# A change to a kernel

A Trainium2 kernel in Tile for eight cores. Each change is traced through the code before it is run; then its result is given, and at the end why.

## The inputs

From the reference program:

~~~python
D_MODEL = 1024
BATCH = 1
SEQ = 512
DEPTH = 1
D_MIX = D_MODEL
D_POOL = D_MIX // 2
POOL_WINDOWS = (2, 4, 8, 16)
N_POOL_GROUPS = len(POOL_WINDOWS)
POOL_GROUP = D_POOL // N_POOL_GROUPS
D_SSM = D_MIX - D_POOL
SSM_GROUP = 16
N_SSM_GROUPS = D_SSM // SSM_GROUP
SSM_STATE = 64
N_DIR = 2
DT_MIN = 0.001
DT_MAX = 0.1
N_EXPERT_GROUPS = 4
EXPERTS_PER_GROUP = 8
TOP_K_IN_GROUP = 2
D_EXPERT = D_MODEL // 4
D_PLE = 256
RMS_EPS = 1e-6
kernel_name = 'hymba_pool_s5_hmoe_block'
F32 = jnp.float32
~~~

The reference program's inputs, by name, type and shape, before any split over the cores:

~~~text
x: bfloat16 [1, 512, 1024]
p: bfloat16 [1, 1, 512, 256]
g_mix: bfloat16 [1, 1024]
w_in: bfloat16 [1, 1024, 1024]
pool_w: bfloat16 [1, 4, 128, 128]
pool_scale: bfloat16 [1, 512]
ssm_a_re: bfloat16 [1, 2, 32, 64]
ssm_a_im: bfloat16 [1, 2, 32, 64]
ssm_log_dt: bfloat16 [1, 2, 32]
ssm_b_re: bfloat16 [1, 2, 32, 64, 16]
ssm_b_im: bfloat16 [1, 2, 32, 64, 16]
ssm_c_re: bfloat16 [1, 2, 32, 16, 64]
ssm_c_im: bfloat16 [1, 2, 32, 16, 64]
ssm_d: bfloat16 [1, 512]
glu_w: bfloat16 [1, 512, 512]
glu_b: bfloat16 [1, 512]
w_out: bfloat16 [1, 1024, 1024]
g_ffn: bfloat16 [1, 1024]
router_grp_w: bfloat16 [1, 1024, 4]
router_grp_b: bfloat16 [1, 4]
router_exp_w: bfloat16 [1, 4, 1024, 8]
router_exp_b: bfloat16 [1, 4, 8]
exp_w_gate: bfloat16 [1, 4, 8, 1024, 256]
exp_w_up: bfloat16 [1, 4, 8, 1024, 256]
exp_w_down: bfloat16 [1, 4, 8, 256, 1024]
g_ple: bfloat16 [1, 1024]
ple_gate_w: bfloat16 [1, 1024, 1024]
ple_gate_b: bfloat16 [1, 1024]
ple_proj_w: bfloat16 [1, 256, 1024]
g_final: bfloat16 [1024]
~~~

## The kernel

This version passes the check below. Parts that the changes do not touch are left out, as marked.

~~~python
import math
import numpy as np
import concourse.bass as bass
from concourse import mybir
AX = ("core_a", "core_b", "hbm")
G8 = [list(range(8))]
BF = mybir.dt.bfloat16
F32 = mybir.dt.float32
U32 = mybir.dt.uint32
OP = mybir.AluOpType
AF = mybir.ActivationFunctionType
AXL = mybir.AxisListType
DBG = {}
KEEP = {"pgb", "pw", "glw", "wo", "pt", "wpp", "wpg", "hT", "VC", "rw", "rbs", "dg", "dgf", "rwb", "rbb", "xo", "gbr", "VR"}
def input_shard_spec():
    return {
        "p": (None, None, AX, None),
        "ssm_a_re": (None, None, AX, None),
        "ssm_a_im": (None, None, AX, None),
        "ssm_log_dt": (None, None, AX),
        "ssm_b_re": (None, None, AX, None, None),
        "ssm_b_im": (None, None, AX, None, None),
# ... lines 23 to 29 left out
def kernel(tc, ins, outs):
    nc = tc.nc
    V, S, P, T, SY = nc.vector, nc.scalar, nc.gpsimd, nc.tensor, nc.sync
# ... lines 33 to 41 left out
    px = px_.__enter__()
    pqs = []
    def ct(shape, dt, name):
        return cp.tile(shape, dt, name=name)
    def wt(shape, dt, name):
        return (wtp if name in KEEP or name[:2] in ("wg", "wu", "wd") else cur[0]).tile(shape, dt, name=name)
    def bank(name, shape=(128, 512), dt=F32):
        return pb.tile(list(shape), dt, name=name, tag="b")
    def quad(name, shape=(128, 4, 512), dt=F32):
        if not pqs:
            px_.__exit__(None, None, None)
            pqs.append(es.enter_context(tc.psum_pool(name="pq", bufs=1)))
        return pqs[0].tile(list(shape), dt, name=name, tag="q")
    def warm(t, n):
        for _ in range(n):
            T.matmul(t[0:64].rearrange("p a b -> p (a b)"), idb[:, 0:64], xT[:, 0, :], start=True, stop=True)
    def dbg(name, ap):
        if name in DBG:
            d = nc.dram_tensor(name, list(ap.shape), ap.dtype)
            P.dma_start(out=d[tuple(slice(None) for _ in ap.shape)], in_=ap)
    pid_sp = SY.partition_id()
    pid_p = P.partition_id()
    es.enter_context(tc.manual_schedule(engines={mybir.EngineType.PE, mybir.EngineType.Activation, mybir.EngineType.DVE, mybir.EngineType.Pool}))
    PC = wt([128, 3, 4], BF, "PC")
    S.dma_start(out=PC[:, 0, :], in_=ins["ssm_a_re"][0].rearrange("d (gp g2) n -> (g2 n) (d gp)", g2=2))
    S.dma_start(out=PC[:, 1, :], in_=ins["ssm_a_im"][0].rearrange("d (gp g2) n -> (g2 n) (d gp)", g2=2))
    ldq = ins["ssm_log_dt"][0].rearrange("d (gp g2) -> g2 (d gp)", g2=2)
    for h in range(2):
        SY.dma_start(out=PC[64 * h:64 * h + 64, 2, :], in_=ldq[h:h + 1, :].to_broadcast([64, 4]))
    VG = wt([8, 128], BF, "VG")
    S.dma_start(out=VG[:], in_=ins["g_mix"][0].rearrange("(k p) -> k p", p=128))
# ... lines 73 to 75 left out
    def ldx(i):
        SY.dma_start(out=xt[i][:], in_=ins["x"][0, 128 * i:128 * (i + 1), :])
# ... lines 78 to 85 left out
    VR = wt([48, 128], BF, "VR")
# ... lines 87 to 89 left out
    for n, k in names:
        off[n] = o
        o += k
    hs = slice(64, 128)
    zr = ct([128, 8, 64], BF, "zr")
    pzr = ct([128, 8, 64], BF, "pzr")
    VA = ct([128, 8, 512], BF, "VA")
    cr = ct([64, 8, 4], F32, "cr")
    cc_ = tc.collective(replica_groups=G8, shared_outs=[zr[:], pzr[hs], VA[:], cr[:]], sems=4)
    cc = cc_.__enter__()
    mz, mp_, mv, mc = cc.sems
    io = ct([128, 128], F32, "io")
    P.iota(io[:], pattern=[[1, 128]], base=0, channel_multiplier=-1, allow_small_or_imprecise_dtypes=True)
    mul = ct([128, 73], F32, "mul")
    P.iota(mul[:, 0:9], pattern=[[1, 9]], base=0, channel_multiplier=0, allow_small_or_imprecise_dtypes=True)
    P.iota(mul[:, 9:73], pattern=[[8, 64]], base=0, channel_multiplier=0, allow_small_or_imprecise_dtypes=True)
    CC = wt([128, 529], F32, "CC")
    P.iota(CC[hs], pattern=[[1, 529]], base=-8, channel_multiplier=0, allow_small_or_imprecise_dtypes=True)
    Bt = wt([128, 2, 4, 16], BF, "Bt")
    P.dma_start(out=Bt[:, 0], in_=ins["ssm_b_re"][0].rearrange("d (gp g2) n c -> (g2 n) (d gp) c", g2=2))
    P.dma_start(out=Bt[:, 1], in_=ins["ssm_b_im"][0].rearrange("d (gp g2) n c -> (g2 n) (d gp) c", g2=2))
    Ct = wt([64, 2, 2, 64], BF, "Ct")
    P.dma_start(out=Ct[:, 0], in_=ins["ssm_c_re"][0].rearrange("d g c n -> (g c) d n"))
    P.dma_start(out=Ct[:, 1], in_=ins["ssm_c_im"][0].rearrange("d g c n -> (g c) d n"))
    epsb = ct([128, 1], F32, "epsb")
    V.memset(epsb[:], 1e-6)
    wrm = ct([128, 1], F32, "wrm")
    def preload(fn):
        S.activation(wrm[:], epsb[:], fn)
    preload(AF.Exp)
    PB = wt([128, 2, 8, 4, 2, 16], BF, "PB")
    V.memset(PB[:], 0.0)
    idb = ct([128, 128], BF, "idb")
    V.tensor_scalar(idb[:], io[:], 0.0, None, OP.is_equal)
    idf = ct([128, 128], F32, "idf")
# ... lines 125 to 127 left out
    onesf = ct([128, 8], F32, "onesf")
    V.memset(onesf[:], 1.0)
    V.tensor_scalar(CC[hs], CC[hs], 0.0, 512.0, OP.max, OP.min)
    RB = wt([128, 2, 4, 9, 2, 16], BF, "RB")
    V.memset(RB[:], 0.0)
    V.memset(VR[0:8, :], 0.0)
    Ks = wt([64, 16, 2, 32], BF, "Ks")
# ... lines 135 to 140 left out
    MG = 12582912.0
# ... lines 142 to 190 left out
    D = wt([128, 2, 4, 8], F32, "D")
# ... lines 192 to 194 left out
    sn = wt([128, 4, 2, 64], F32, "sn")
    cs = wt([128, 4, 64], F32, "cs")
    cosb = cs[:].unsqueeze(2).to_broadcast([128, 4, 2, 64])
# ... lines 198 to 200 left out
    def pk(ri):
        return D[:, ri].rearrange("p q e -> p e q").unsqueeze(3).to_broadcast([128, 8, 4, 16])
    def bk(ri):
        return bb[:, ri].unsqueeze(1).to_broadcast([128, 8, 4, 16])
    def pbl(ri):
        for h in range(2):
            h_ = slice(64 * h, 64 * h + 64)
            (V.tensor_add if ri else V.tensor_sub)(PB[h_, ri, :, :, h, :], t1[h_, ri], t2[h_, ri])
    PT = wt([128, 2, 8, 128], BF, "PT")
    def ptr(ri):
        pp = px.tile([128, 8, 128], BF, name=f"ptp{ri}", tag="x")
        for e in range(8):
            T.transpose(pp[:, e, :], PB[:, ri, e].rearrange("p q a c -> p (q a c)"), idb[:])
        S.copy(PT[:, ri], pp[:])
    for ri in range(2):
        V.tensor_tensor(t1[:, ri], pk(1), bk(ri), OP.mult)
        V.tensor_tensor(t2[:, ri], pk(0), bk(1 - ri), OP.mult)
    P.tensor_mul(wis[:], wi[:].rearrange("p k h c -> p k (h c)"), VCg[:].unsqueeze(2).to_broadcast([128, 8, 128]))
    coef = wt([128, 4, 2, 64], F32, "coef")
    tpq = [px.tile([128, 8, 128], BF, name=f"tp{i}", tag="x") for i in range(4)]
    xT = wt([128, 8, 512], BF, "xT")
    cps = bank("cps", (128, 2, 2, 2, 2, 16))
    Cs = wt([128, 2, 4, 16], F32, "Cs")
    gram = bank("gram", (128, 4, 128))
    zps = bank("zps")
    ssr = bank("ssr", (128, 512))
    gm_ = wt([128, 4, 128], F32, "gm_")
    rs = wt([128, 4], F32, "rs")
    def xtr(i):
        for k in range(8):
            T.transpose(tpq[i][:, k, :], xt[i][:, 128 * k:128 * (k + 1)], idb[:])
    def xg_(i):
        ts = slice(128 * i, 128 * i + 128)
        for k in range(8):
            T.matmul(gram[:, i], xT[:, k, ts], xT[:, k, ts], start=(k == 0), stop=(k == 7))
    def xz(i):
        ts = slice(128 * i, 128 * i + 128)
        for k in range(8):
            T.matmul(zps[:, ts], wis[:, k, :], xT[:, k, ts], start=(k == 0), stop=(k == 7))
    def xcp(E, i, k0=0, k1=8):
        (E.copy if E is S else E.tensor_copy)(xT[:, k0:k1, 128 * i:128 * i + 128], tpq[i][:, k0:k1])
    def rmask(i):
        V.tensor_tensor(gm_[:, i], gram[:, i], idf[:], OP.mult)
    def rsum(i):
        for j in (i, i + 1):
            T.matmul(ssr[:, j:j + 1], gm_[:, j], onesf[:, 0:1], start=True, stop=True)
        S.activation(rs[:, i:i + 2], ssr[:, i:i + 2], AF.Sqrt, bias=epsb[:], scale=1.0 / 1024)
        V.reciprocal(rs[:, i:i + 2], rs[:, i:i + 2])
    def rbro(i):
        for j in (i, i + 1):
            T.matmul(rps[:, 128 * j:128 * (j + 1)], rs[:, j:j + 1].to_broadcast([128, 128]), idf[:], start=True, stop=True)
        S.copy(rb[:, 128 * i:128 * i + 256], rps[:, 128 * i:128 * i + 256])
    rb = wt([128, 512], F32, "rb")
    U = wt([128, 512], BF, "U")
    xtr(0)
    xtr(1)
    xcp(S, 0)
    xcp(S, 1)
    S.activation(sn[:, :, 0, :], agj[:, 0], AF.Sin, scale=2 * math.pi)
    S.activation(sn[:, :, 1, :], agj[:, 0], AF.Sin, scale=-2 * math.pi)
    S.activation(cs[:], agj[:, 1], AF.Sin, bias=hpi[:], scale=-2 * math.pi)
    for ri in range(2):
        for d in range(2):
            T.matmul(cps[:, ri, d].rearrange("p a b c -> p (a b c)"), Cd[:, 2 * ri + d].rearrange("p a n -> p (a n)"), idb[0:64, 0:64], start=True, stop=True)
    for h in range(2):
        h_ = slice(64 * h, 64 * h + 64)
        S.copy(Cs[h_, 0], cps[h_, 0, :, :, h, :].rearrange("p d g c -> p (d g) c"))
        S.mul(Cs[h_, 1], cps[h_, 1, :, :, h, :].rearrange("p d g c -> p (d g) c"), -1.0)
    preload(AF.Sqrt)
    xg_(0)
    xg_(1)
    xtr(2)
    xtr(3)
    xcp(S, 2)
    xcp(S, 3)
    pbl(0)
    xz(0)
    ptr(0)
    xz(1)
    pbl(1)
    rmask(0)
    rmask(1)
    xg_(2)
    rps = bank("rps")
    rsum(0)
    xg_(3)
    rbro(0)
    rmask(2)
    rmask(3)
    ptr(1)
    xz(2)
    rsum(2)
    rbro(2)
    xz(3)
    preload(AF.Gelu_apprx_tanh)
    r1 = wt([128, 2, 4, 9, 16], F32, "r1")
    r2 = wt([128, 2, 4, 9, 16], F32, "r2")
    def pk9(ri):
        return pwr[:, ri].unsqueeze(3).to_broadcast([128, 4, 9, 16])
    def ck(ri):
        return Cs[:, ri].unsqueeze(2).to_broadcast([128, 4, 9, 16])
    def rbp_(E, ri):
        E.tensor_tensor(r1[:, ri], pk9(1), ck(ri), OP.mult)
        E.tensor_tensor(r2[:, ri], pk9(0), ck(1 - ri), OP.mult)
    def rbc(E, ri):
        for h in range(2):
            h_ = slice(64 * h, 64 * h + 64)
            (E.tensor_sub if ri else E.tensor_add)(RB[h_, ri, :, :, h, :], r1[h_, ri], r2[h_, ri])
    P.tensor_copy(coef[:], em[:, :, 8:9].unsqueeze(2).to_broadcast([128, 4, 2, 64]))
    P.memset(coef[:, :, :, 0:1], 0.0)
    dmb = wt([64, 32], BF, "dmb")
    P.tensor_add(dmb[:], idb[0:64, 0:32], idb[0:64, 32:64])
    P.tensor_tensor(dmb[:], dmb[:], sd[:].to_broadcast([64, 32]), OP.mult)
    rbp_(P, 1)
    rbp_(P, 0)
    rbc(P, 0)
    rbc(V, 1)
    for i in range(2):
        c_ = slice(256 * i, 256 * i + 256)
        V.tensor_tensor(U[0:64, c_], zps[0:64, c_], rb[0:64, c_], OP.mult)
    V.tensor_copy(U[64:128, ::-1], U[0:64])
    zq = gm_[:].rearrange("p i t -> p (i t)")
    S.copy(zq[hs], zps[hs])
    zp = wt([128, 512], F32, "zp")
    dbg("U", U[:])
    gg = pid_p // 2
    hw = P.snap(1 + gg + (gg * (gg - 1)) // 2 + (gg // 3))
    i64 = ct([128, 64], F32, "i64")
    P.iota(i64[:], pattern=[[1, 64]], base=0, channel_multiplier=0, allow_small_or_imprecise_dtypes=True)
    for h in range(2):
        V.tensor_scalar(lt[:, h, :], io[0:64, 0:64], 0.0, None, OP.is_gt)
    rcn = wt([128, 33], F32, "rcn")
    for o_, n_, c_ in ((0, 17, 0), (17, 16, 496)):
        P.tensor_sub(rcn[hs, o_:o_ + n_], CC[hs, bass.ds(hw + (8 + c_), n_)], CC[hs, bass.ds(8 + c_ - hw, n_)])
    V.reciprocal(rcn[hs], rcn[hs])
    CP = wt([128, 529], F32, "CP")
    P.memset(CP[hs, 0:9], 0.0)
    def ldv_(eng, n, k):
        src = ins[n][:] if n == "g_final" else ins[n][0]
        eng.dma_start(out=VR[off[n]:off[n] + k, :], in_=src.rearrange("(k p) -> k p", p=128))
# ... lines 341 to 345 left out
    pw = wt([128, 8, 128], BF, "pw")
# ... lines 347 to 349 left out
    wo = wt([128, 8, 1024], BF, "wo")
# ... lines 351 to 366 left out
    def pace(gate, out_, in_):
        d = SY.dma_start(out=out_, in_=in_)
        for x in [gate] + paced[-2:-1]:
            if x is not None:
                tc.add_manual_dep(d.ins, x.name, mybir.DependencyInfo(mybir.DependencyClass.Sync, mybir.DependencyReason.DATA), reason="pace")
        paced.append(d.ins)
# ... lines 373 to 377 left out
    wpgv = ins["ple_gate_w"][0].rearrange("(k p) f -> p k f", p=128)
    def ldgu(gate, g):
        pace(gate, wg[g][:], ins["exp_w_gate"][0, g, 0].rearrange("(k p) f -> p k f", p=128))
        pace(gate, wu[g][:], ins["exp_w_up"][0, g, 0].rearrange("(k p) f -> p k f", p=128))
    ldgu(None, 0)
    P.tensor_tensor(zp[hs], zq[hs], rb[hs], OP.mult)
    pz = wt([128, 8, 64], BF, "pz")
    pzf = pz[:].rearrange("p a b -> p (a b)")
    vps = bank("vps", (128, 64), BF)
    T.transpose(vps[:, 8:52], VR[8:52, :] if False else VR[0:48, :], idb[0:48, 0:48]) if False else None
    T.transpose(vps[:, 0:48], VR[0:48, :], idb[0:48, 0:48])
    VC = wt([128, 48], F32, "VC")
    V.tensor_copy(VC[:], vps[:, 0:48])
    def vc(n, k):
        return VC[:, off[n]:off[n] + k]
    X4 = quad("X4")
    Ur = U[:].rearrange("p (j s) -> p j s", s=8)
    for ri in range(2):
        for s in range(8):
            for q in range(4):
                qs = slice(32 * q, 32 * q + 32)
                T.matmul(X4[:, q, 64 * ri:64 * ri + 64], PT[qs, ri, 7 - s, :], Ur[qs, :, s], start=(s == 0), stop=(s == 7), tile_position=(32 * q, 0))
    Xv = X4[:, :, 0:128].rearrange("p q (r j) -> p q r j", r=2)
    e1 = wt([128, 4, 2, 64], F32, "e1")
    e2 = wt([128, 4, 2, 64], F32, "e2")
    V.tensor_tensor(e1[:], Xv, cosb, OP.mult)
    V.tensor_tensor(e2[:], Xv[:, :, ::-1, :], sn[:], OP.mult)
    V.tensor_add(e1[:], e1[:], e2[:])
    sp = wt([128, 4, 2, 64], F32, "sp")
    fl = "p q r j -> p (q r j)"
    V.tensor_tensor_scan(sp[:].rearrange(fl), coef[:].rearrange(fl), e1[:].rearrange(fl), 0.0, OP.mult, OP.add)
    V.tensor_tensor(e2[:], sp[:, :, ::-1, :], sn[:], OP.mult)
    V.tensor_tensor(e1[:], sp[:], cosb, OP.mult)
    Sb = wt([128, 4, 2, 64], BF, "Sb")
    V.tensor_sub(Sb[:], e1[:], e2[:])
    dbg("Sb", Sb[:])
    V.tensor_tensor_scan(CP[hs, 9:521], onesb[hs, 0:1].to_broadcast([64, 512]), zp[hs], 0.0, OP.mult, OP.add)
    V.tensor_copy(CP[hs, 521:529], CP[hs, 520:521].to_broadcast([64, 8]))
    tot = zq
    P.tensor_sub(tot[hs], CP[hs, bass.ds(hw + 8, 512)], CP[hs, bass.ds(8 - hw, 512)])
    rw = wt([128, 8, 40], F32, "rw")
    V.memset(rw[:, :, 4:8], 0.0)
    gf = vc("g_ffn", 8).unsqueeze(2)
    V.tensor_mul(rw[:, :, 0:4], rwb[:, :, 0:4], gf.to_broadcast([128, 8, 4]))
    V.tensor_mul(rw[:, :, 8:40], rwb[:, :, 4:36], gf.to_broadcast([128, 8, 32]))
    cg = ct([128, 32], F32, "cg")
    P.iota(cg[:].rearrange("p (g e) -> p g e", g=4), pattern=[[1, 4], [0, 8]], base=0, channel_multiplier=0, allow_small_or_imprecise_dtypes=True)
    i64b = ct([128, 64], BF, "i64b")
    V.tensor_copy(i64b[:], i64[:])
    Y = bank("Y", (64, 64, 8))
    kps = bank("kps", (64, 2, 8, 32))
    for gp in range(2):
        for d in (1, 0):
            q = 2 * d + gp
            for ri in range(2):
                T.matmul(kps[32 * gp:32 * gp + 32, d].rearrange("p k c -> p (k c)"), PB[:, ri, 0, q].rearrange("p a c -> p (a c)"), RB[:, ri, q, 0:8].rearrange("p k a c -> p (k a c)"), start=(ri == 0), stop=(ri == 1), skip_group_check=True, tile_position=(0, 32 * gp))
        T.matmul(kps[32 * gp:32 * gp + 32, 0, 0], idb[0:64, 32 * gp:32 * gp + 32], dmb[:], start=False, stop=True, skip_group_check=True, tile_position=(0, 32 * gp))
    warm(Y, 4)
    for gp in range(2):
        g_ = slice(32 * gp, 32 * gp + 32)
        S.copy(Ks[g_, :, gp, :], kps[g_].rearrange("p d k c -> p (d k) c"))
    dg = wt([128, 8, 128], BF, "dg")
    dgf = wt([128, 8, 128], BF, "dgf")
    for k in range(8):
        S.mul(dg[:, k], idb[:], VC[:, off["g_ffn"] + k:off["g_ffn"] + k + 1])
    Uc = Ur[0:64]
    for tau in range(8):
        for d in range(2):
            o_, i_ = (slice(tau, 8), slice(0, 8 - tau)) if d == 0 else (slice(0, 8 - tau), slice(tau, 8))
            T.matmul(Y[:, :, o_], Ks[:, 8 * d + tau].rearrange("p g c -> p (g c)"), Uc[:, :, i_], start=(tau == 0 and d == 0), stop=False, skip_group_check=True)
    for t in range(8):
        for ri in range(2):
            for q in range(4):
                d, gp = q // 2, q % 2
                if d == 0:
                    o_, r_ = Y[32 * gp:32 * gp + 32, 1:64, t], Sb[:, q, ri, 0:63]
                else:
                    o_, r_ = Y[32 * gp:32 * gp + 32, 0:63, 7 - t], Sb[:, q, ri, 62::-1]
                T.matmul(o_, RB[:, ri, q, t + 1].rearrange("p a c -> p (a c)"), r_, start=False, stop=(t == 7 and ri == 1), skip_group_check=True, tile_position=(0, 32 * gp))
    if "ysb" in DBG:
        ysb = wt([64, 512], F32, "ysb")
        V.tensor_copy(ysb[:], Y[:].rearrange("p j t -> p (j t)"))
        dbg("ysb", ysb[:])
    zs = wt([128, 8, 64], BF, "zs")
    zi = S.activation(zs[0:64].rearrange("p a b -> p (a b)"), Y[:].rearrange("p j t -> p (j t)"), AF.Gelu_apprx_tanh)
    V.tensor_copy(zs[64:128], zs[0:64])
    V.scalar_tensor_tensor(pzf[hs, 16:496], tot[hs, 16:496], rcn[hs, 16:17], zp[hs, 16:496], OP.mult, OP.subtract)
    for o_, c_ in ((0, 0), (17, 496)):
        V.tensor_tensor(tot[hs, c_:c_ + 16], tot[hs, c_:c_ + 16], rcn[hs, o_:o_ + 16], OP.mult)
        pzi = V.tensor_sub(pzf[hs, c_:c_ + 16], tot[hs, c_:c_ + 16], zp[hs, c_:c_ + 16])
    dbg("pz", pz[hs])
    rbp = bank("rbp", (128, 40))
    T.matmul(rbp[:], onesb[0:1, :], rbb[:], start=True, stop=True)
    rbs = wt([128, 40], F32, "rbs")
    V.tensor_copy(rbs[:], rbp[:])
    ptq = bank("ptq", (128, 2, 64), BF)
    for k in range(2):
        T.transpose(ptq[:, k, :], pt[:, 128 * k:128 * (k + 1)], idb[0:64, 0:64])
    pT = ct([128, 2, 64], BF, "pT")
    V.tensor_copy(pT[:], ptq[:])
    n1 = cc.remote_dma_broadcast_einops(zr[:], zs[:], remote_sem=mz, rearrange="R p S f -> S p R f")
    n2 = cc.remote_dma_broadcast_einops(pzr[hs], pz[hs], remote_sem=mp_, rearrange="R p S f -> S p R f")
    for g in range(1, 4):
        ldgu(pzi.ins, g)
    cc.wait_inc(mz, n1, acquire=[zr[:]])
    cc.wait_inc(mp_, n2, acquire=[pzr[hs]])
    def exch(dst, src, stream=None, **kw):
        with tc.collective(replica_groups=G8, shared_outs=[dst], sems=1, stream=stream) as cc:
            (r,) = cc.sems
            n = cc.remote_dma_broadcast_einops(dst, src, remote_sem=r, **kw)
            cc.wait_inc(r, n, acquire=[dst])
    hps = [bank(f"hps{b_}", (128, 4, 128)) for b_ in range(2)]
    warm(hps[0], 7)
    zn = wt([128, 4, 64], BF, "zn")
    zrv = zr[:].rearrange("p (a b) f -> p a b f", b=2)
    V.tensor_copy(zn[0:64], zrv[0:64, :, 0, :])
    S.copy(zn[64:128], zrv[64:128, :, 1, :])
    gps = bank("gps", (128, 4, 64))
    for m in range(4):
        T.matmul(gps[:, m], gbr[:, 128 * m:128 * (m + 1)], onesb[0:1, 0:64], start=True, stop=False)
        for k in range(4):
            T.matmul(gps[:, m], glw[:, k, 128 * m:128 * (m + 1)], zn[:, k, :], start=False, stop=(k == 3))
    aps = bank("aps", (128, 4, 64))
    for r in range(8):
        T.matmul(aps[:, r // 2], pw[hs, r, :], pzr[hs, r, :], start=(r % 2 == 0), stop=(r % 2 == 1), tile_position=(64, 0))
    aT = wt([128, 4, 64], BF, "aT")
    V.scalar_tensor_tensor(aT[:], aps[:], 2.0, vc("pool_scale", 4).unsqueeze(2).to_broadcast([128, 4, 64]), OP.mult, OP.mult)
    gth = wt([128, 4, 64], F32, "gth")
    S.activation(gth[:], gps[:], AF.Tanh, scale=0.5)
    sT = wt([128, 4, 64], BF, "sT")
    V.scalar_tensor_tensor(sT[:], gth[:], 1.0, zn[:], OP.add, OP.mult)
    preload(AF.Sqrt)
    for m in range(8):
        for k in range(4):
            T.matmul(hps[m // 4][:, m % 4, 0:64], wo[:, k, 128 * m:128 * (m + 1)], aT[:, k, :], start=(m % 4 == 0 and k == 0), stop=False, skip_group_check=True)
    hT = ct([128, 8, 64], F32, "hT")
    hb = wt([128, 8, 64], BF, "hb_")
    sq = wt([128, 8, 64], BF, "sq")
    for b_ in range(2):
        ms = slice(4 * b_, 4 * b_ + 4)
# ... lines 518 to 539 left out
    es2.close()
    cur[0] = es.enter_context(tc.sbuf_pool(name="late", bufs=1, reuse_waits="tile"))
    vtm = wt([128, 512], BF, "vtm")
    S.mul(vtm[:], vps2[:].rearrange("p a b -> p (a b)"), r_f[:])
# ... lines 544 to 546 left out
    L = wt([64, 40], F32, "L")
# ... lines 548 to 571 left out
    V.tensor_copy(i8f[:], i8[:, 0:2])
    V.scalar_tensor_tensor(w2[:, 2:3], w2[:, 1:2], 1.0, gs[:], OP.add, OP.mult)
    V.reciprocal(w2[:, 2:3], w2[:, 2:3])
    c8 = wt([64, 2, 32], F32, "c8")
    V.tensor_scalar(c8[:, 0], i64[0:64, 0:32], i8f[:, 1:2], w2[:, 1:2], OP.is_equal, OP.mult)
    cb = wt([64, 8, 4], F32, "cb")
    V.scalar_tensor_tensor(c8[:, 1], i64[0:64, 0:32], i8f[:, 0:1], c8[:, 0], OP.is_equal, OP.add)
    cbi = V.tensor_scalar(cb[:].rearrange("p e g -> p g e"), c8[:, 1].rearrange("p (g e) -> p g e", g=4), w2[:, 2:3], None, OP.mult)
    for g in range(4):
        pace(cbi.ins, wd[g][:], ins["exp_w_down"][0, g, 0].rearrange("(k p) f -> p k f", p=128))
    pace(cbi.ins, wpp[:], ins["ple_proj_w"][0].rearrange("(k p) f -> p k f", p=128))
    for k in range(4):
        pace(cbi.ins, wpg[:, 2 * k:2 * k + 2], wpgv[:, 2 * k:2 * k + 2])
    n4 = cc.remote_dma_broadcast_einops(cr[:], cb[:], remote_sem=mc, rearrange="R p S g -> S p R g")
    cc.wait_inc(mc, n4, acquire=[cr[:]])
    cc.wait_inc(mv, n3, acquire=[VA[:]])
    cc_.__exit__(None, None, None)
    mrx = wt([128, 4, 8, 128], BF, "mrx")
    OA = wt([128, 8, 512], BF, "OA")
    c2_ = tc.collective(replica_groups=G8, shared_outs=[mrx[:], OA[:]], sems=6)
    c2 = c2_.__enter__()
    dbg("cr", cr[:])
    for k in range(8):
        S.mul(dgf[:, k], idb[:], VC[:, off["g_final"] + k:off["g_final"] + k + 1])
    mk = wt([64, 8, 4], BF, "mk")
    V.tensor_scalar(mk[:], cr[:], 0.0, None, OP.is_gt)
    nm = wt([128, 8, 4], F32, "nm")
    for h in range(2):
        V.tensor_scalar(nm[64 * h:64 * h + 64], cr[:], 0.0, 1000.0, OP.is_le, OP.mult)
    st4 = quad("st4")
    pps2 = st4[:, 3, 0:32].rearrange("p (r g) -> p r g", g=4)
    for _ in range(20):
        T.matmul(st4[:, 2], idb[:], wo[:, 0, 0:512], start=True, stop=True)
    T.matmul(pps2.rearrange("p r g -> p (r g)"), lt[:].rearrange("p h t -> p (h t)"), mk[0:64].rearrange("p r g -> p (r g)"), start=True, stop=False)
    for s in range(1, 8):
        T.matmul(pps2[:, s:8].rearrange("p r g -> p (r g)"), onesb[0:64, :], mk[0:64, 0:8 - s].rearrange("p r g -> p (r g)"), start=False, stop=(s == 7))
    posm = wt([128, 32], BF, "posm")
    V.tensor_tensor(posm[:], pps2.rearrange("p r g -> p (r g)"), nm[:].rearrange("p r g -> p (r g)"), OP.add)
    oh = wt([128, 8, 4, 64], BF, "oh")
    ohv = oh[:].rearrange("p r g s -> p (r g) s")
    for E, r0, r1_ in ((V, 0, 2), (V, 2, 4), (V, 4, 6), (V, 6, 8)):
        E.tensor_tensor(ohv[:, 4 * r0:4 * r1_], posm[:, 4 * r0:4 * r1_].unsqueeze(2).to_broadcast([128, 8, 64]), i64b[:].unsqueeze(1).to_broadcast([128, 8, 64]), OP.is_equal)
    wa = wt([64, 8], F32, "wa")
    V.tensor_reduce(wa[:], cr[:], AXL.X, OP.add)
    dw = wt([64, 8, 64], BF, "dw")
    V.scalar_tensor_tensor(dw[:], idf[0:64, 0:64].unsqueeze(1).to_broadcast([64, 8, 64]), 0.5, wa[0:64].unsqueeze(2).to_broadcast([64, 8, 64]), OP.mult, OP.mult)
    xgb = [bank(f"xgb{i}", (128, 2, 256)) for i in range(4)]
    for r in range(8):
        for c in range(4):
            for h in range(2):
                h_ = slice(64 * h, 64 * h + 64)
                T.matmul(xgb[2 * h + c // 2][:, c % 2], VA[h_, r, 128 * c:128 * (c + 1)], oh[h_, r].rearrange("p g s -> p (g s)"), start=(r == 0 and c % 2 == 0), stop=(r == 7), skip_group_check=True, tile_position=(64 * h, 0))
    xg = wt([128, 8, 256], BF, "xg")
    for i in (0, 2, 1, 3):
        if i < 2:
            V.tensor_copy(xg[:, 2 * i:2 * i + 2], xgb[i][:])
        else:
            S.copy(xg[:, 2 * i:2 * i + 2], xgb[i][:])
    dbg("xg", xg[:])
    St = wt([128, 2, 512], BF, "St")
    ye = wt([128, 2, 1024], BF, "ye")
    hg = [wt([128, 2, 2, 64], BF, f"hg{pr}") for pr in range(2)]
    def gateup(g):
        gu = bank(f"gu{g}", (128, 4, 64))
        for fc in range(4):
            w = (wg if fc < 2 else wu)[g]
            for k in range(8):
                T.matmul(gu[:, fc], w[:, k, 128 * (fc % 2):128 * (fc % 2) + 128], xg[:, k, 64 * g:64 * g + 64], start=(k == 0), stop=(k == 7))
        tg = wt([128, 2, 64], F32, f"tg{g}")
        S.activation(tg[:], gu[:, 0:2], AF.Tanh, scale=0.5)
        V.scalar_tensor_tensor(tg[:], tg[:], 1.0, gu[:, 0:2], OP.add, OP.mult)
        V.tensor_tensor(hg[g // 2][:, g % 2], tg[:], gu[:, 2:4], OP.mult)
    def down(pr):
        for n in range(2):
            yp = bank(f"yp{pr}{n}")
            for fc in range(2):
                for g2 in range(2):
                    T.matmul(yp[64 * g2:64 * g2 + 64], hg[pr][:, g2, fc, :], wd[2 * pr + g2][:, fc, 512 * n:512 * n + 512], start=(fc == 0), stop=(fc == 1), tile_position=(0, 64 * g2))
            if n:
                S.copy(ye[:, pr, 512 * n:512 * n + 512], yp[:])
            else:
                V.tensor_copy(ye[:, pr, 512 * n:512 * n + 512], yp[:])
    gateup(0)
    gateup(1)
    for pr in range(2):
        for r in range(8):
            T.matmul(st4[:, pr, 64 * r:64 * r + 64], oh[0:64, r, 2 * pr:2 * pr + 2].rearrange("p g s -> p (g s)"), dw[:, r, :], start=True, stop=True)
    gateup(2)
    S.copy(St[:], st4[:, 0:2])
    down(0)
    gateup(3)
    ppp = bank("ppp", (128, 8, 64))
    for m in range(8):
        for k in range(2):
            T.matmul(ppp[:, m], wpp[:, k, 128 * m:128 * (m + 1)], pT[:, k, :], start=(k == 0), stop=(k == 1))
    pj = wt([128, 8, 64], F32, "pj")
    S.mul(pj[:], ppp[:], 0.5)
    preload(AF.Sqrt)
    down(1)
    mo = wt([128, 4, 8, 2, 64], BF, "mo")
# ... lines 672 to 674 left out
        for pr in range(2):
# ... lines 676 to 687 left out
    h3 = wt([128, 8, 64], BF, "h3")
    sq3 = wt([128, 8, 64], BF, "sq3")
# ... lines 690 to 693 left out
    for b_ in range(2):
        ms = slice(4 * b_, 4 * b_ + 4)
        for i in (2 * b_, 2 * b_ + 1):
            for r in range(8):
                T.matmul(h2p[b_][:, 2 * (i % 2):2 * (i % 2) + 2].rearrange("p m t -> p (m t)"), idb[:], mrx[:, i, r], start=(r == 0), stop=(r == 7))
        V.tensor_tensor(h2[:, ms], hT[:, ms], h2p[b_][:], OP.add)
        V.tensor_tensor(h2g[:, ms], h2[:, ms], vc("g_ple", 8)[:, ms].unsqueeze(2).to_broadcast([128, 4, 64]), OP.mult)
        S.activation(sq2[:, ms], h2[:, ms], AF.Square)
    pg = [bank(f"pg{b_}", (128, 4, 64)) for b_ in range(2)]
    def pgmm(m, k0, k1):
        for k in range(k0, k1):
            T.matmul(pg[m // 4][:, m % 4], wpg[:, k, 128 * m:128 * (m + 1)], h2g[:, k, :], start=(m % 4 == 0 and k == 0), stop=False, skip_group_check=True)
    for m in range(8):
        pgmm(m, 0, 4)
    for m in range(8):
        T.matmul(s2p[:], onesb[:], sq2[:, m, :], start=(m == 0), stop=(m == 7))
    r2_ = wt([128, 64], F32, "r2_")
    S.activation(r2_[:], s2p[:], AF.Sqrt, bias=epsb[:], scale=1.0 / 1024)
    preload(AF.Tanh)
    std = wt([1, 64], BF, "std")
    V.tensor_copy(std[:], r2_[0:1])
    V.reciprocal(r2_[:], r2_[:])
    ga = wt([128, 8, 64], F32, "ga")
    for b_ in range(2):
        ms = slice(4 * b_, 4 * b_ + 4)
        for m in range(4 * b_, 4 * b_ + 4):
            pgmm(m, 4, 8)
            T.matmul(pg[b_][:, m % 4], pgb[:, 128 * m:128 * (m + 1)], std[:], start=False, stop=True, skip_group_check=True)
        V.tensor_tensor(ga[:, ms], pg[b_][:], r2_[:].unsqueeze(1).to_broadcast([128, 4, 64]), OP.mult)
        S.activation(ga[:, ms], ga[:, ms], AF.Tanh, scale=0.5)
    preload(AF.Sqrt)
    for b_ in range(2):
        ms = slice(4 * b_, 4 * b_ + 4)
        V.scalar_tensor_tensor(ga[:, ms], ga[:, ms], 1.0, pj[:, ms], OP.add, OP.mult)
        (P if b_ == 0 else V).tensor_add(h3[:, ms], h2[:, ms], ga[:, ms])
        S.activation(sq3[:, ms], h3[:, ms], AF.Square)
    s3p = bank("s3p", (128, 8))
    for m in range(8):
        for h in range(2):
            T.matmul(s3p[64 * h:64 * h + 64, 0:1], sq3[:, m, :], onesb[:, 0:1], start=(m == 0), stop=(m == 7), tile_position=(0, 64 * h))
    r3 = wt([128, 1], F32, "r3")
    S.activation(r3[:], s3p[:, 0:1], AF.Sqrt, bias=epsb[:], scale=1.0 / 1024)
    V.reciprocal(r3[:], r3[:])
    ot = wt([128, 512], BF, "ot")
    ov = out[0].rearrange("(r t) (h c) -> h t r c", t=64, h=2)
    ops = [bank(f"ops{h}", (128, 4, 128)) for h in range(2)]
    for m in range(8):
        h = m // 4
# ... lines 742 to 744 left out
        h_ = slice(64 * h, 64 * h + 64)
# ... lines 746 to 751 left out
    for h in range(2):
        h_ = slice(64 * h, 64 * h + 64)
        c2.wait_inc(c2.sems[4 + h], no[h], acquire=[OA[h_]])
    c2_.__exit__(None, None, None)
    for h in range(2):
        (SY if h else S).dma_start(out=ov[h], in_=OA[64 * h:64 * h + 64])
    es.close()
~~~

## The check

Each version is built for the chip and then run in the instruction-level simulator with its race detector on. The run must end, and the outputs must be finite and agree with the reference within bounds. A version can fail by a data race, a semaphore race, a deadlock, NaN or inf, wrong values, a read of memory that it has not written, or a refusal by the build. The simulator fills memory that was never written with NaN and refuses most reads of bytes that still belong to an earlier tile. Tile gives a tile its slot at its first write; tiles of one tag take their slots in the order in which the code first writes them, while other ready work may be reordered; a deadlock over slots is found when the kernel is built.

## Change 1, to the kernel above

~~~diff
--- before.py
+++ after.py
@@ -47,11 +47,12 @@
         return (wtp if name in KEEP or name[:2] in ("wg", "wu", "wd") else cur[0]).tile(shape, dt, name=name)
     def bank(name, shape=(128, 512), dt=F32):
         return pb.tile(list(shape), dt, name=name, tag="b")
-    def quad(name, shape=(128, 4, 512), dt=F32):
+    def quad(name):
         if not pqs:
             px_.__exit__(None, None, None)
             pqs.append(es.enter_context(tc.psum_pool(name="pq", bufs=1)))
-        return pqs[0].tile(list(shape), dt, name=name, tag="q")
+        return (pqs[0].tile([128, 3, 512], F32, name=name + "a", tag="qa"),
+                pqs[0].tile([128, 512], F32, name=name + "b", tag="qb"))
     def warm(t, n):
         for _ in range(n):
             T.matmul(t[0:64].rearrange("p a b -> p (a b)"), idb[:, 0:64], xT[:, 0, :], start=True, stop=True)
@@ -91,7 +92,7 @@
         off[n] = o
         o += k
     hs = slice(64, 128)
-    zr = ct([128, 8, 64], BF, "zr")
+    zr = ct([64, 8, 64], BF, "zr")
     pzr = ct([128, 8, 64], BF, "pzr")
     VA = ct([128, 8, 512], BF, "VA")
     cr = ct([64, 8, 4], F32, "cr")
@@ -223,9 +224,9 @@
     Cs = wt([128, 2, 4, 16], F32, "Cs")
     gram = bank("gram", (128, 4, 128))
     zps = bank("zps")
-    ssr = bank("ssr", (128, 512))
     gm_ = wt([128, 4, 128], F32, "gm_")
     rs = wt([128, 4], F32, "rs")
+    ss = wt([128, 4], F32, "ss")
     def xtr(i):
         for k in range(8):
             T.transpose(tpq[i][:, k, :], xt[i][:, 128 * k:128 * (k + 1)], idb[:])
@@ -240,16 +241,7 @@
     def xcp(E, i, k0=0, k1=8):
         (E.copy if E is S else E.tensor_copy)(xT[:, k0:k1, 128 * i:128 * i + 128], tpq[i][:, k0:k1])
     def rmask(i):
-        V.tensor_tensor(gm_[:, i], gram[:, i], idf[:], OP.mult)
-    def rsum(i):
-        for j in (i, i + 1):
-            T.matmul(ssr[:, j:j + 1], gm_[:, j], onesf[:, 0:1], start=True, stop=True)
-        S.activation(rs[:, i:i + 2], ssr[:, i:i + 2], AF.Sqrt, bias=epsb[:], scale=1.0 / 1024)
-        V.reciprocal(rs[:, i:i + 2], rs[:, i:i + 2])
-    def rbro(i):
-        for j in (i, i + 1):
-            T.matmul(rps[:, 128 * j:128 * (j + 1)], rs[:, j:j + 1].to_broadcast([128, 128]), idf[:], start=True, stop=True)
-        S.copy(rb[:, 128 * i:128 * i + 256], rps[:, 128 * i:128 * i + 256])
+        V.scalar_tensor_tensor(gm_[:, i], gram[:, i], 1.0, idf[:], OP.mult, OP.mult, accum_out=ss[:, i:i + 1])
     rb = wt([128, 512], F32, "rb")
     U = wt([128, 512], BF, "U")
     xtr(0)
@@ -266,32 +258,33 @@
         h_ = slice(64 * h, 64 * h + 64)
         S.copy(Cs[h_, 0], cps[h_, 0, :, :, h, :].rearrange("p d g c -> p (d g) c"))
         S.mul(Cs[h_, 1], cps[h_, 1, :, :, h, :].rearrange("p d g c -> p (d g) c"), -1.0)
-    preload(AF.Sqrt)
-    xg_(0)
-    xg_(1)
     xtr(2)
     xtr(3)
     xcp(S, 2)
     xcp(S, 3)
+    preload(AF.Sqrt)
+    xg_(0)
+    xg_(1)
     pbl(0)
     xz(0)
+    xz(1)
+    for i in range(2):
+        rmask(i)
+    pbl(1)
+    xg_(2)
     ptr(0)
-    xz(1)
-    pbl(1)
-    rmask(0)
-    rmask(1)
-    xg_(2)
+    xg_(3)
+    xz(2)
+    xz(3)
+    for i in range(2, 4):
+        rmask(i)
     rps = bank("rps")
-    rsum(0)
-    xg_(3)
-    rbro(0)
-    rmask(2)
-    rmask(3)
+    S.activation(rs[:], ss[:], AF.Sqrt, bias=epsb[:], scale=1.0 / 1024)
+    V.reciprocal(rs[:], rs[:])
     ptr(1)
-    xz(2)
-    rsum(2)
-    rbro(2)
-    xz(3)
+    for j in range(4):
+        T.matmul(rps[:, 128 * j:128 * (j + 1)], rs[:, j:j + 1].to_broadcast([128, 128]), idf[:], start=True, stop=True)
+    S.copy(rb[:], rps[:])
     preload(AF.Gelu_apprx_tanh)
     r1 = wt([128, 2, 4, 9, 16], F32, "r1")
     r2 = wt([128, 2, 4, 9, 16], F32, "r2")
@@ -320,7 +313,6 @@
         V.tensor_tensor(U[0:64, c_], zps[0:64, c_], rb[0:64, c_], OP.mult)
     V.tensor_copy(U[64:128, ::-1], U[0:64])
     zq = gm_[:].rearrange("p i t -> p (i t)")
-    S.copy(zq[hs], zps[hs])
     zp = wt([128, 512], F32, "zp")
     dbg("U", U[:])
     gg = pid_p // 2
@@ -380,7 +372,6 @@
         pace(gate, wg[g][:], ins["exp_w_gate"][0, g, 0].rearrange("(k p) f -> p k f", p=128))
         pace(gate, wu[g][:], ins["exp_w_up"][0, g, 0].rearrange("(k p) f -> p k f", p=128))
     ldgu(None, 0)
-    P.tensor_tensor(zp[hs], zq[hs], rb[hs], OP.mult)
     pz = wt([128, 8, 64], BF, "pz")
     pzf = pz[:].rearrange("p a b -> p (a b)")
     vps = bank("vps", (128, 64), BF)
@@ -390,26 +381,53 @@
     V.tensor_copy(VC[:], vps[:, 0:48])
     def vc(n, k):
         return VC[:, off[n]:off[n] + k]
-    X4 = quad("X4")
+    Y = bank("Y", (64, 64, 8))
+    kps = bank("kps", (64, 2, 8, 32))
+    for gp in range(2):
+        for d in (1, 0):
+            q = 2 * d + gp
+            for ri in range(2):
+                T.matmul(kps[32 * gp:32 * gp + 32, d].rearrange("p k c -> p (k c)"), PB[:, ri, 0, q].rearrange("p a c -> p (a c)"), RB[:, ri, q, 0:8].rearrange("p k a c -> p (k a c)"), start=(ri == 0), stop=(ri == 1), skip_group_check=True, tile_position=(0, 32 * gp))
+        T.matmul(kps[32 * gp:32 * gp + 32, 0, 0], idb[0:64, 32 * gp:32 * gp + 32], dmb[:], start=False, stop=True, skip_group_check=True, tile_position=(0, 32 * gp))
+    for gp in range(2):
+        g_ = slice(32 * gp, 32 * gp + 32)
+        S.copy(Ks[g_, :, gp, :], kps[g_].rearrange("p d k c -> p (d k) c"))
+    S.copy(zq[hs], zps[hs])
+    X4a, X4b = quad("X4")
+    for _ in range(1):
+        T.matmul(X4b[0:64], idb[:, 0:64], xT[:, 0, :], start=True, stop=True)
     Ur = U[:].rearrange("p (j s) -> p j s", s=8)
     for ri in range(2):
         for s in range(8):
             for q in range(4):
                 qs = slice(32 * q, 32 * q + 32)
-                T.matmul(X4[:, q, 64 * ri:64 * ri + 64], PT[qs, ri, 7 - s, :], Ur[qs, :, s], start=(s == 0), stop=(s == 7), tile_position=(32 * q, 0))
-    Xv = X4[:, :, 0:128].rearrange("p q (r j) -> p q r j", r=2)
+                T.matmul((X4a[:, q] if q < 3 else X4b)[:, 64 * ri:64 * ri + 64], PT[qs, ri, 7 - s, :], Ur[qs, :, s], start=(s == 0), stop=(s == 7), tile_position=(32 * q, 0))
     e1 = wt([128, 4, 2, 64], F32, "e1")
     e2 = wt([128, 4, 2, 64], F32, "e2")
-    V.tensor_tensor(e1[:], Xv, cosb, OP.mult)
-    V.tensor_tensor(e2[:], Xv[:, :, ::-1, :], sn[:], OP.mult)
-    V.tensor_add(e1[:], e1[:], e2[:])
     sp = wt([128, 4, 2, 64], F32, "sp")
-    fl = "p q r j -> p (q r j)"
-    V.tensor_tensor_scan(sp[:].rearrange(fl), coef[:].rearrange(fl), e1[:].rearrange(fl), 0.0, OP.mult, OP.add)
-    V.tensor_tensor(e2[:], sp[:, :, ::-1, :], sn[:], OP.mult)
-    V.tensor_tensor(e1[:], sp[:], cosb, OP.mult)
     Sb = wt([128, 4, 2, 64], BF, "Sb")
-    V.tensor_sub(Sb[:], e1[:], e2[:])
+    qv, qp = slice(0, 3), slice(3, 4)
+    Xva = X4a[:, :, 0:128].rearrange("p q (r j) -> p q r j", r=2)
+    Xvb = X4b[:, 0:128].rearrange("p (q r j) -> p q r j", q=1, r=2)
+    def rot0(E, X, q):
+        E.tensor_tensor(e1[:, q], X, cosb[:, q], OP.mult)
+        E.tensor_tensor(e2[:, q], X[:, :, ::-1, :], sn[:, q], OP.mult)
+        E.tensor_add(e1[:, q], e1[:, q], e2[:, q])
+    def rscan(q):
+        fl = "p q r j -> p (q r j)"
+        V.tensor_tensor_scan(sp[:, q].rearrange(fl), coef[:, q].rearrange(fl), e1[:, q].rearrange(fl), 0.0, OP.mult, OP.add)
+    def rot1(E, q):
+        E.tensor_tensor(e2[:, q], sp[:, q, ::-1, :], sn[:, q], OP.mult)
+        E.tensor_tensor(e1[:, q], sp[:, q], cosb[:, q], OP.mult)
+        E.tensor_sub(Sb[:, q], e1[:, q], e2[:, q])
+    S.copy(sp[:, qp], Xvb)
+    rot0(P, sp[:, qp], qp)
+    rot0(V, Xva, qv)
+    rscan(qv)
+    rscan(qp)
+    P.tensor_tensor(zp[hs], zq[hs], rb[hs], OP.mult)
+    rot1(P, qp)
+    rot1(V, qv)
     dbg("Sb", Sb[:])
     V.tensor_tensor_scan(CP[hs, 9:521], onesb[hs, 0:1].to_broadcast([64, 512]), zp[hs], 0.0, OP.mult, OP.add)
     V.tensor_copy(CP[hs, 521:529], CP[hs, 520:521].to_broadcast([64, 8]))
@@ -424,18 +442,6 @@
     P.iota(cg[:].rearrange("p (g e) -> p g e", g=4), pattern=[[1, 4], [0, 8]], base=0, channel_multiplier=0, allow_small_or_imprecise_dtypes=True)
     i64b = ct([128, 64], BF, "i64b")
     V.tensor_copy(i64b[:], i64[:])
-    Y = bank("Y", (64, 64, 8))
-    kps = bank("kps", (64, 2, 8, 32))
-    for gp in range(2):
-        for d in (1, 0):
-            q = 2 * d + gp
-            for ri in range(2):
-                T.matmul(kps[32 * gp:32 * gp + 32, d].rearrange("p k c -> p (k c)"), PB[:, ri, 0, q].rearrange("p a c -> p (a c)"), RB[:, ri, q, 0:8].rearrange("p k a c -> p (k a c)"), start=(ri == 0), stop=(ri == 1), skip_group_check=True, tile_position=(0, 32 * gp))
-        T.matmul(kps[32 * gp:32 * gp + 32, 0, 0], idb[0:64, 32 * gp:32 * gp + 32], dmb[:], start=False, stop=True, skip_group_check=True, tile_position=(0, 32 * gp))
-    warm(Y, 4)
-    for gp in range(2):
-        g_ = slice(32 * gp, 32 * gp + 32)
-        S.copy(Ks[g_, :, gp, :], kps[g_].rearrange("p d k c -> p (d k) c"))
     dg = wt([128, 8, 128], BF, "dg")
     dgf = wt([128, 8, 128], BF, "dgf")
     for k in range(8):
@@ -445,6 +451,8 @@
         for d in range(2):
             o_, i_ = (slice(tau, 8), slice(0, 8 - tau)) if d == 0 else (slice(0, 8 - tau), slice(tau, 8))
             T.matmul(Y[:, :, o_], Ks[:, 8 * d + tau].rearrange("p g c -> p (g c)"), Uc[:, :, i_], start=(tau == 0 and d == 0), stop=False, skip_group_check=True)
+    for _ in range(6):
+        T.matmul(X4b[0:64], idb[:, 0:64], xT[:, 0, :], start=True, stop=True)
     for t in range(8):
         for ri in range(2):
             for q in range(4):
@@ -458,14 +466,8 @@
         ysb = wt([64, 512], F32, "ysb")
         V.tensor_copy(ysb[:], Y[:].rearrange("p j t -> p (j t)"))
         dbg("ysb", ysb[:])
-    zs = wt([128, 8, 64], BF, "zs")
-    zi = S.activation(zs[0:64].rearrange("p a b -> p (a b)"), Y[:].rearrange("p j t -> p (j t)"), AF.Gelu_apprx_tanh)
-    V.tensor_copy(zs[64:128], zs[0:64])
-    V.scalar_tensor_tensor(pzf[hs, 16:496], tot[hs, 16:496], rcn[hs, 16:17], zp[hs, 16:496], OP.mult, OP.subtract)
-    for o_, c_ in ((0, 0), (17, 496)):
-        V.tensor_tensor(tot[hs, c_:c_ + 16], tot[hs, c_:c_ + 16], rcn[hs, o_:o_ + 16], OP.mult)
-        pzi = V.tensor_sub(pzf[hs, c_:c_ + 16], tot[hs, c_:c_ + 16], zp[hs, c_:c_ + 16])
-    dbg("pz", pz[hs])
+    zs = wt([64, 8, 64], BF, "zs")
+    zi = S.activation(zs[:].rearrange("p a b -> p (a b)"), Y[:].rearrange("p j t -> p (j t)"), AF.Gelu_apprx_tanh)
     rbp = bank("rbp", (128, 40))
     T.matmul(rbp[:], onesb[0:1, :], rbb[:], start=True, stop=True)
     rbs = wt([128, 40], F32, "rbs")
@@ -475,9 +477,14 @@
         T.transpose(ptq[:, k, :], pt[:, 128 * k:128 * (k + 1)], idb[0:64, 0:64])
     pT = ct([128, 2, 64], BF, "pT")
     V.tensor_copy(pT[:], ptq[:])
+    for o_, c_ in ((0, 0), (17, 496)):
+        P.tensor_tensor(tot[hs, c_:c_ + 16], tot[hs, c_:c_ + 16], rcn[hs, o_:o_ + 16], OP.mult)
+        P.tensor_sub(pzf[hs, c_:c_ + 16], tot[hs, c_:c_ + 16], zp[hs, c_:c_ + 16])
+    pzi = V.scalar_tensor_tensor(pzf[hs, 16:496], tot[hs, 16:496], rcn[hs, 16:17], zp[hs, 16:496], OP.mult, OP.subtract)
+    dbg("pz", pz[hs])
     n1 = cc.remote_dma_broadcast_einops(zr[:], zs[:], remote_sem=mz, rearrange="R p S f -> S p R f")
     n2 = cc.remote_dma_broadcast_einops(pzr[hs], pz[hs], remote_sem=mp_, rearrange="R p S f -> S p R f")
-    for g in range(1, 4):
+    for g in range(1, 3):
         ldgu(pzi.ins, g)
     cc.wait_inc(mz, n1, acquire=[zr[:]])
     cc.wait_inc(mp_, n2, acquire=[pzr[hs]])
@@ -487,19 +494,20 @@
             n = cc.remote_dma_broadcast_einops(dst, src, remote_sem=r, **kw)
             cc.wait_inc(r, n, acquire=[dst])
     hps = [bank(f"hps{b_}", (128, 4, 128)) for b_ in range(2)]
-    warm(hps[0], 7)
+    warm(hps[0], 8)
     zn = wt([128, 4, 64], BF, "zn")
     zrv = zr[:].rearrange("p (a b) f -> p a b f", b=2)
-    V.tensor_copy(zn[0:64], zrv[0:64, :, 0, :])
-    S.copy(zn[64:128], zrv[64:128, :, 1, :])
+    V.tensor_copy(zn[0:64], zrv[:, :, 0, :])
+    S.copy(zn[64:128], zrv[:, :, 1, :])
     gps = bank("gps", (128, 4, 64))
+    aps = bank("aps", (128, 4, 64))
     for m in range(4):
+        if m == 3:
+            for r in range(8):
+                T.matmul(aps[:, r // 2], pw[hs, r, :], pzr[hs, r, :], start=(r % 2 == 0), stop=(r % 2 == 1), tile_position=(64, 0))
         T.matmul(gps[:, m], gbr[:, 128 * m:128 * (m + 1)], onesb[0:1, 0:64], start=True, stop=False)
         for k in range(4):
             T.matmul(gps[:, m], glw[:, k, 128 * m:128 * (m + 1)], zn[:, k, :], start=False, stop=(k == 3))
-    aps = bank("aps", (128, 4, 64))
-    for r in range(8):
-        T.matmul(aps[:, r // 2], pw[hs, r, :], pzr[hs, r, :], start=(r % 2 == 0), stop=(r % 2 == 1), tile_position=(64, 0))
     aT = wt([128, 4, 64], BF, "aT")
     V.scalar_tensor_tensor(aT[:], aps[:], 2.0, vc("pool_scale", 4).unsqueeze(2).to_broadcast([128, 4, 64]), OP.mult, OP.mult)
     gth = wt([128, 4, 64], F32, "gth")
@@ -577,6 +585,7 @@
     cb = wt([64, 8, 4], F32, "cb")
     V.scalar_tensor_tensor(c8[:, 1], i64[0:64, 0:32], i8f[:, 0:1], c8[:, 0], OP.is_equal, OP.add)
     cbi = V.tensor_scalar(cb[:].rearrange("p e g -> p g e"), c8[:, 1].rearrange("p (g e) -> p g e", g=4), w2[:, 2:3], None, OP.mult)
+    ldgu(cbi.ins, 3)
     for g in range(4):
         pace(cbi.ins, wd[g][:], ins["exp_w_down"][0, g, 0].rearrange("(k p) f -> p k f", p=128))
     pace(cbi.ins, wpp[:], ins["ple_proj_w"][0].rearrange("(k p) f -> p k f", p=128))
@@ -598,13 +607,15 @@
     nm = wt([128, 8, 4], F32, "nm")
     for h in range(2):
         V.tensor_scalar(nm[64 * h:64 * h + 64], cr[:], 0.0, 1000.0, OP.is_le, OP.mult)
-    st4 = quad("st4")
-    pps2 = st4[:, 3, 0:32].rearrange("p (r g) -> p r g", g=4)
+    st3, st1 = quad("st")
+    pps2 = st1[:, 0:32].rearrange("p (r g) -> p r g", g=4)
     for _ in range(20):
-        T.matmul(st4[:, 2], idb[:], wo[:, 0, 0:512], start=True, stop=True)
+        T.matmul(st3[:, 2], idb[:], wo[:, 0, 0:512], start=True, stop=True)
     T.matmul(pps2.rearrange("p r g -> p (r g)"), lt[:].rearrange("p h t -> p (h t)"), mk[0:64].rearrange("p r g -> p (r g)"), start=True, stop=False)
     for s in range(1, 8):
         T.matmul(pps2[:, s:8].rearrange("p r g -> p (r g)"), onesb[0:64, :], mk[0:64, 0:8 - s].rearrange("p r g -> p (r g)"), start=False, stop=(s == 7))
+    for _ in range(5):
+        T.matmul(st3[:, 2], idb[:], wo[:, 0, 0:512], start=True, stop=True)
     posm = wt([128, 32], BF, "posm")
     V.tensor_tensor(posm[:], pps2.rearrange("p r g -> p (r g)"), nm[:].rearrange("p r g -> p (r g)"), OP.add)
     oh = wt([128, 8, 4, 64], BF, "oh")
@@ -616,11 +627,12 @@
     dw = wt([64, 8, 64], BF, "dw")
     V.scalar_tensor_tensor(dw[:], idf[0:64, 0:64].unsqueeze(1).to_broadcast([64, 8, 64]), 0.5, wa[0:64].unsqueeze(2).to_broadcast([64, 8, 64]), OP.mult, OP.mult)
     xgb = [bank(f"xgb{i}", (128, 2, 256)) for i in range(4)]
-    for r in range(8):
-        for c in range(4):
-            for h in range(2):
-                h_ = slice(64 * h, 64 * h + 64)
-                T.matmul(xgb[2 * h + c // 2][:, c % 2], VA[h_, r, 128 * c:128 * (c + 1)], oh[h_, r].rearrange("p g s -> p (g s)"), start=(r == 0 and c % 2 == 0), stop=(r == 7), skip_group_check=True, tile_position=(64 * h, 0))
+    for rr, cs_ in ((range(4), range(4)), (range(4, 8), (0, 1)), (range(4, 8), (2, 3))):
+        for r in rr:
+            for c in cs_:
+                for h in range(2):
+                    h_ = slice(64 * h, 64 * h + 64)
+                    T.matmul(xgb[2 * h + c // 2][:, c % 2], VA[h_, r, 128 * c:128 * (c + 1)], oh[h_, r].rearrange("p g s -> p (g s)"), start=(r == 0 and c % 2 == 0), stop=(r == 7), skip_group_check=True, tile_position=(64 * h, 0))
     xg = wt([128, 8, 256], BF, "xg")
     for i in (0, 2, 1, 3):
         if i < 2:
@@ -635,7 +647,7 @@
         gu = bank(f"gu{g}", (128, 4, 64))
         for fc in range(4):
             w = (wg if fc < 2 else wu)[g]
-            for k in range(8):
+            for k in (0, 1, 4, 5, 2, 3, 6, 7):
                 T.matmul(gu[:, fc], w[:, k, 128 * (fc % 2):128 * (fc % 2) + 128], xg[:, k, 64 * g:64 * g + 64], start=(k == 0), stop=(k == 7))
         tg = wt([128, 2, 64], F32, f"tg{g}")
         S.activation(tg[:], gu[:, 0:2], AF.Tanh, scale=0.5)
@@ -655,9 +667,9 @@
     gateup(1)
     for pr in range(2):
         for r in range(8):
-            T.matmul(st4[:, pr, 64 * r:64 * r + 64], oh[0:64, r, 2 * pr:2 * pr + 2].rearrange("p g s -> p (g s)"), dw[:, r, :], start=True, stop=True)
+            T.matmul(st3[:, pr, 64 * r:64 * r + 64], oh[0:64, r, 2 * pr:2 * pr + 2].rearrange("p g s -> p (g s)"), dw[:, r, :], start=True, stop=True)
     gateup(2)
-    S.copy(St[:], st4[:, 0:2])
+    S.copy(St[:], st3[:, 0:2])
     down(0)
     gateup(3)
     ppp = bank("ppp", (128, 8, 64))
@@ -707,6 +719,8 @@
         pgmm(m, 0, 4)
     for m in range(8):
         T.matmul(s2p[:], onesb[:], sq2[:, m, :], start=(m == 0), stop=(m == 7))
+    for m in range(8):
+        pgmm(m, 4, 8)
     r2_ = wt([128, 64], F32, "r2_")
     S.activation(r2_[:], s2p[:], AF.Sqrt, bias=epsb[:], scale=1.0 / 1024)
     preload(AF.Tanh)
@@ -717,7 +731,6 @@
     for b_ in range(2):
         ms = slice(4 * b_, 4 * b_ + 4)
         for m in range(4 * b_, 4 * b_ + 4):
-            pgmm(m, 4, 8)
             T.matmul(pg[b_][:, m % 4], pgb[:, 128 * m:128 * (m + 1)], std[:], start=False, stop=True, skip_group_check=True)
         V.tensor_tensor(ga[:, ms], pg[b_][:], r2_[:].unsqueeze(1).to_broadcast([128, 4, 64]), OP.mult)
         S.activation(ga[:, ms], ga[:, ms], AF.Tanh, scale=0.5)
@@ -726,7 +739,10 @@
         ms = slice(4 * b_, 4 * b_ + 4)
         V.scalar_tensor_tensor(ga[:, ms], ga[:, ms], 1.0, pj[:, ms], OP.add, OP.mult)
         (P if b_ == 0 else V).tensor_add(h3[:, ms], h2[:, ms], ga[:, ms])
-        S.activation(sq3[:, ms], h3[:, ms], AF.Square)
+        if b_:
+            V.tensor_mul(sq3[:, ms], h3[:, ms], h3[:, ms])
+        else:
+            S.activation(sq3[:, ms], h3[:, ms], AF.Square)
     s3p = bank("s3p", (128, 8))
     for m in range(8):
         for h in range(2):
~~~

### Trace

**1. Inventory, in diff order.**
- `quad`: one 4-bank tile of tag `q` becomes two tiles, `[128, 3, 512]` F32 (tag `qa`) and `[128, 512]` F32 (tag `qb`).
- `zr`: 128 to 64 partitions.
- `ssr` bank, `rsum` and `rbro` removed; new `ss` `[128, 4]`; `rmask` uses `accum_out`.
- PE, ACT and DVE reordered around `xg_`, `xz`, `ptr`; one Sqrt over four columns.
- `zq` copy and `zp` product moved later.
- `Y`/`kps` moved before X4; `warm(Y, 4)` gone.
- X4 split; rotations split between DVE (q 0..2) and Pool (q 3).
- Six dummy matmuls into `X4b`; `zs` 64 partitions; `pz` edges on Pool, middle last.
- `ldgu` 3 moved behind `cbi`; `warm(hps[0], 8)`; `zn` sources; `aps` inside the `gps` loop.
- `st4` split; five more dummy matmuls; `xgb` order; `gateup` k order; `pgmm` order; half of `sq3` on DVE.

**2. PSUM space of the split.** `qa` is 3 × 2048 = 6144 bytes per partition, and `qb` is 2048. Together they take four banks, as the old `[128, 4, 512]` F32 did. `X4a[:, q]` is one whole bank for q = 0, 1, 2, and `X4b` is the fourth. The pool still opens at the first `quad` call, now after both `ptr` calls. The closed `px` tiles have their last readers in `S.copy(PT[:, ri], pp[:])` and `xcp`, all earlier in the code. The opening lines of `pb` and `px` are left out, but the bank total does not change.

**3. Is the accumulated sum the right quantity, and legal?** `V.scalar_tensor_tensor(gm_[:, i], gram[:, i], 1.0, idf[:], OP.mult, OP.mult, accum_out=ss[:, i:i + 1])` has one PSUM tensor input and one SBUF input, with fp32 output. The Trainium skill's PSUM page allows VectorE one PSUM tensor input, so the operands are legal. Each row has one nonzero product, its diagonal, and a sum over 128 columns gives the token's squared norm. That is what `ssr` formed with `onesf`. The skill does not say which operation this accumulator uses; a product would give 0. A sum is the natural meaning, but no printed line proves it, so some risk remains. The four `ss` columns are written by i = 0, 1, 2, 3 before `S.activation(rs[:], ss[:], AF.Sqrt, ...)`.

**4. Gram and zps groups.** PE runs xg 0, xg 1, xz 0, xz 1, xg 2, ptr(0), xg 3, xz 2, xz 3. Each `start=(k == 0)` follows the `stop` of the previous group in that bank, so clearing the bank's bits breaks no open sum. `rmask(0)` and `rmask(1)` read the gram bank before xg 2 writes it, and Tile serializes engines in one bank of a tensor. `ptr(0)` needs `pbl(0)` and `ptr(1)` needs `pbl(1)`; both precede in code and on DVE. `rps[m, n] = rs[n]` for each 128-column block, and j = 0..3 fills all 512 before `S.copy(rb[:], rps[:])`.

**5. Can the bank tag deadlock without `warm(Y, 4)`?** First writes of tag `b` now run cps, gram, zps, rps, vps, kps, Y, rbp, ptq, hps0, gps, aps, hps1. Suppose four slots. vps takes cps's slot, whose readers are the `Cs` copies. kps takes gram's, freed by `rmask(3)`. Y may need zps's, whose last reader is now `S.copy(zq[hs], zps[hs])`. That copy stands on ACT behind the `Ks` copies, which need only kps. PE issues kps before Y, so the chain is kps → Ks copy → zq copy → Y, with no way back. Then rbp, ptq, hps0 and gps need slots, and rps, vps, kps and Y are each drained by a copy or gelu emitted earlier. aps and hps1 need two more, and rbp and ptq are drained by `rbs` and `pT`.

**6. X4 matmuls.** The dummy `T.matmul(X4b[0:64], idb[:, 0:64], xT[:, 0, :], start=True, stop=True)` occupies all 128 rows and closes its group. For ri 0, s 0, q 3 the output is `X4b[:, 0:64]` with start; s = 7 stops it. ri 1 restarts at columns 64:128 after ri 0 is complete; old data survives because only bits are cleared. Different row tiles q write different banks, as required. Columns 0:128 are fully written on 128 partitions before `Xvb` is read.

**7. Rotation split.** Does Pool touch PSUM? `S.copy(sp[:, qp], Xvb)` first moves q 3 to SBUF, and `rot0(P, sp[:, qp], qp)` reads `sp`, `cosb`, `sn`, `e1` and `e2`, all SBUF. Shapes are `[128, 1, 2, 64]` on both sides. DVE's `rscan(qp)` then overwrites `sp[:, qp]`, which Pool has read; Tile tracks that write-after-read. The scan over q 0..2 has 384 elements, and q 3 has 128. `coef[:, :, :, 0:1]` is zero, so each 64-element run restarts and splitting the scan changes no value.

**8. Cross-engine cycle?** Pool: rot0(q 3), zp, rot1(q 3), then `tot`. DVE: rot0, rscan(qv), rscan(qp), rot1, the CP scan. rscan(qp) waits only on Pool's rot0. Pool's zp waits on `rb` and on the zq copy from ACT, which stands before the `sp` copy. rot1 waits on rscan(qp); the CP scan waits on zp. Every edge goes forward. Both Pool halves work on the same partitions, so no core reads another core's output.

**9. Six dummies into X4b.** They overwrite what `Xvb` covered. The only reader is the `sp` copy, earlier on ACT and a tracked dependency. They lie inside Y's open accumulation, but in another bank. Y's first write, tau 0 and d 0, covers `0:8` on all 64 partitions with start, so the missing warm-up leaves nothing unwritten.

**10. Exchange of z.** `zs` `[64, 8, 64]` goes to `zr` `[64, 8, 64]` under the same pattern; `cb` to `cr` also uses 64 partitions. `S.copy(zn[64:128], zrv[:, :, 1, :])` reads partitions 0..63 and writes 64..127 with one input. The old upper half held `V.tensor_copy(zs[64:128], zs[0:64])`, so the data are identical. No printed reader of `zr[64:128]` remains.

**11. pz.** Edges 0:16 and 496:512 come from Pool, and 16:496 from DVE: all 512 columns. `tot` slices are disjoint. The operands all lie in `hs` and in SBUF. The broadcast follows all three writes.

**12. Weights and st.** `ldgu(cbi.ins, 3)` still precedes `gateup(3)` and `wg` tiles belong to `wtp`; `wd` is already first written at that place. `pace` only adds backward dependencies. `pps2` is `st1[:, 0:32]`; the extra dummies hit `st3[:, 2]`, never read. `St` reads `st3[:, 0:2]`.

**13. Late loops.** In xgb, r 0..3 run all c, then r 4..7 for c 0, 1 and c 2, 3: each (r, c, h) occurs once, and starts happen only at r 0 with even c, before that bank's odd c. gateup's k order begins at 0 and ends at 7. `pgmm(m, 4, 8)` runs before the `pgb` stop, with no second start. aps and gps are separate banks, and aps finishes its four groups before `aT`. `V.tensor_mul(sq3...)` squares the same bf16 `h3`.

**14. Weighing.** No hunk yields an unordered access, unwritten read, cycle or lost sum. The riskiest new access is DVE overwriting `sp[:, qp]` after ACT's copy and Pool's read; `rot0(P, sp[:, qp], qp)` standing before `rscan(qp)`, with tracked dependencies, closes it. The meaning of `accum_out` is the main remaining doubt. The forecast is that the version passes.

Verdict before the run: it passes the check (chance of passing: 82 in 100).

### Result

The version passed the check.

## Why change 1 passed

A near version was refused by the build:

~~~text
ValueError: Not enough space for pool "early" with 90.90625 kb per partition, max_allocated=0 in MemoryType.SB. There was 90.71875 kb per partition left
Pool allocated at kernel.py:39
~~~

From that version to this one (the hunks that bear on the fault; 9 others are left out):

~~~diff
--- before.py
+++ after.py
@@ -225,7 +225,7 @@
     gram = bank("gram", (128, 4, 128))
     zps = bank("zps")
-    ssr = bank("ssr", (128, 512))
     gm_ = wt([128, 4, 128], F32, "gm_")
     rs = wt([128, 4], F32, "rs")
+    ss = wt([128, 4], F32, "ss")
     def xtr(i):
         for k in range(8):
@@ -414,7 +421,6 @@
         E.tensor_tensor(e1[:, q], sp[:, q], cosb[:, q], OP.mult)
         E.tensor_sub(Sb[:, q], e1[:, q], e2[:, q])
-    xs3 = wt([128, 1, 2, 64], F32, "xs3")
-    S.copy(xs3[:], Xvb)
-    rot0(P, xs3[:], qp)
+    S.copy(sp[:, qp], Xvb)
+    rot0(P, sp[:, qp], qp)
     rot0(V, Xva, qv)
     rscan(qv)
~~~

The tightest place is SBUF space. `wt` puts any name outside `KEEP` (and not starting with `wg`, `wu` or `wd`) in `cur[0]`. The message names pool "early", whose opening is left out. `cur[0]` becomes pool "late" only after `es2.close()`, and `xs3` and `ss` are made before that, so they fall in the pool before it, which fits the name "early".

The near version wanted 90.90625 kb with 90.71875 left, short by 0.1875 kb, or 192 bytes. It held `xs3 = wt([128, 1, 2, 64], F32, "xs3")`: 2 × 64 × 4 = 512 bytes per partition. This version replaces that staging tile with `S.copy(sp[:, qp], Xvb)` and `rot0(P, sp[:, qp], qp)`, so the 512 bytes go. It adds `ss`, 16 bytes, 32 if padded. The sum is then at most 90.90625 − 0.5 + 0.03125 = 90.4375 kb, about 288 bytes under the limit. `ssr` is a `bank` tile in PSUM and gives no SBUF back.

The reuse of `sp` is sound because Pool's `rot0` reads `sp[:, qp]` before `rscan(qp)` overwrites it in code order, and Tile tracks that write after read. The copy also keeps Pool off PSUM, which the Trainium skill's PSUM page forbids it. The space rule comes from the message. The simulator pass settles nothing about the chip.

The trace in hindsight. Step 7 decided the legality and ordering of the `sp` copy, and step 14 rightly called that the riskiest access. The trace never added up SBUF: step 2 counts PSUM only, so the limit that refused the near version, 192 bytes over, went unexamined; the new `ss` takes only 16 to 32 bytes and, by the count above, leaves about 288 free, which made that harmless. The result settles step 3's doubt as far as this kernel needs: `accum_out` does not form a product, since wrong values would otherwise follow. Step 5 rested on a guess ("Suppose four slots"), as the `pb` line is left out; the build found no slot deadlock.

To carry over. When a change stages a PSUM result in SBUF for Pool, add the bytes of any new staging tile to its pool; if an existing tile is reused instead, check that its early reader comes before the later write in code.
